# A change to a kernel

A Trainium2 kernel in Tile. Each change is traced through the code before it is run; then its result is given, and at the end why.

## The inputs

From the reference program:

~~~python
D_MODEL = 2048
BATCH = 1
SEQ = 512
DEPTH = 1
CHUNK = 64
Q_BLOCK = 128
EPS = 1e-6
CONV_WIDTH = 1024
CONV_K = 3
MLA_HEADS = 16
Q_LORA = 512
KV_LORA = 512
QK_NOPE = 128
QK_ROPE = 64
V_HEAD = 128
MLA_WIDTH = MLA_HEADS * V_HEAD
ROPE_THETA = 10000.0
MEM_TOKENS = 256
MEM_HEADS = 4
MEM_HEAD_DIM = 256
MEM_WIDTH = MEM_HEADS * MEM_HEAD_DIM
IN_SPLITS = (
    CONV_WIDTH, CONV_WIDTH, CONV_WIDTH, CONV_WIDTH,
    Q_LORA, KV_LORA, QK_ROPE, MLA_WIDTH,
    MEM_WIDTH, MEM_WIDTH,
    D_MODEL, D_MODEL, D_MODEL,
)
IN_WIDTH = sum(IN_SPLITS)
kernel_name = "hybrid_conv_mla_memory_block"
_drawn_inputs = setup_inputs
def setup_inputs(seed: int = 0) -> dict:
    key = jax.random.key(seed)
    ks = jax.random.split(key, 24)
    f32 = jnp.float32
    def w(k, shape, fan_in):
        return jax.random.normal(k, shape, f32) * (fan_in ** -0.5)
    def gain(k, shape):
        return 1.0 + 0.02 * jax.random.normal(k, shape, f32)
    x = jax.random.normal(ks[0], (BATCH, SEQ, D_MODEL), f32)
    offsets = jax.random.randint(ks[1], (BATCH, 1), 0, 64, dtype=jnp.int32) * CHUNK
    positions = (offsets + jnp.arange(SEQ, dtype=jnp.int32)[None, :]).astype(jnp.int32)
    mem = jax.random.normal(ks[2], (BATCH, MEM_TOKENS, D_MODEL), f32)
    L = DEPTH
    return {
        "x": x,
        "positions": positions,
        "mem": mem,
        "norm_g": gain(ks[3], (L, D_MODEL)),
        "w_in": w(ks[4], (L, D_MODEL, IN_WIDTH), D_MODEL),
        "conv_w": w(ks[5], (L, CONV_K, CONV_WIDTH), CONV_K),
        "w_conv_out": w(ks[6], (L, CONV_WIDTH, D_MODEL), CONV_WIDTH),
        "mla_q_norm_g": gain(ks[7], (L, Q_LORA)),
        "w_uq": w(ks[8], (L, Q_LORA, MLA_HEADS * (QK_NOPE + QK_ROPE)), Q_LORA),
        "mla_kv_norm_g": gain(ks[9], (L, KV_LORA)),
        "w_ukv": w(ks[10], (L, KV_LORA, MLA_HEADS * (QK_NOPE + V_HEAD)), KV_LORA),
        "mla_qn_nope_g": gain(ks[11], (L, QK_NOPE)),
        "mla_qn_rope_g": gain(ks[12], (L, QK_ROPE)),
        "mla_kn_nope_g": gain(ks[13], (L, QK_NOPE)),
        "mla_kn_rope_g": gain(ks[14], (L, QK_ROPE)),
        "w_mla_out": w(ks[15], (L, MLA_WIDTH, D_MODEL), MLA_WIDTH),
        "mem_norm_g": gain(ks[16], (L, D_MODEL)),
        "w_mem_kv": w(ks[17], (L, D_MODEL, 2 * MEM_WIDTH), D_MODEL),
        "mem_qn_g": gain(ks[18], (L, MEM_HEAD_DIM)),
        "mem_kn_g": gain(ks[19], (L, MEM_HEAD_DIM)),
        "w_mem_out": w(ks[20], (L, MEM_WIDTH, D_MODEL), MEM_WIDTH),
        "w_o": w(ks[21], (L, D_MODEL, D_MODEL), D_MODEL),
    }
def setup_inputs(seed=0):
    import zlib
    import numpy as np
    out = dict(_drawn_inputs(seed))
    spreads = {}
    factors = {'norm_g': 4.709,
     'mla_q_norm_g': 42.467,
     'mla_kv_norm_g': 50.678,
     'mla_qn_nope_g': 48.624,
     'mla_qn_rope_g': 64.0,
     'mla_kn_nope_g': 49.142,
     'mla_kn_rope_g': 64.0,
     'mem_norm_g': 43.198,
     'mem_qn_g': 44.11,
     'mem_kn_g': 46.175}
    for name, (base, spread) in spreads.items():
        noise = np.random.default_rng([zlib.crc32(name.encode()), seed]).standard_normal(out[name].shape)
        drawn = base * np.exp(spread * noise) if base else spread * noise
        out[name] = __import__('jax').numpy.asarray(drawn.astype(out[name].dtype))
    for name, factor in factors.items():
        out[name] = (out[name] * factor).astype(out[name].dtype)
    return out
~~~

## The kernel

This version passes the check below. Parts that the changes do not touch are left out, as marked.

~~~python
from collections import defaultdict
from contextlib import ExitStack
import numpy as np
import concourse.bacc as bacc
import concourse.bass as bass
import concourse.tile as tile
from concourse import mybir
from concourse.bass_utils import run_bass_kernel_spmd
F32 = mybir.dt.float32
F32R = mybir.dt.float32r
I32 = mybir.dt.int32
AF = mybir.ActivationFunctionType
ALU = mybir.AluOpType
AX = mybir.AxisListType
P = 128
S = 512
D = 2048
KB = D // P
NTB = S // P
HS = S // 2
M = 256
EPS = 1e-6
HEADS = 16
NG = HEADS // 2
MLA_SCALE = float(np.float32(192) ** np.float32(-0.5))
MEM_SCALE = 1.0 / 16.0
NEG = -1e30
MAGIC = 12582912.0
KC = 2
ORDER_FIRST = "ppppp0p0p0p1p1p0p1"
ORDER = "pp0Lppp01pp01pp01p"
ORDER_LAST = "0p0p1pLp0p1p0p1p1"
LOAD_X = (6, 7, 8, 9, 10, 11, 12, 13)
MAKE_H = 17
LINE = 512
SMALL_FILL = 16
TOP_FILL = 120
G_NORM, G_MEM, G_Q, G_KV, G_QN, G_KN, G_MQ, G_MK, G_CONV, G_END = (
    0, 16, 32, 36, 40, 41, 42, 44, 46, 70)
def parts_of(value, bits, n):
    out = []
    for _ in range(n):
        if value == 0.0:
            out.append(0.0)
            continue
        e = int(np.floor(np.log2(value)))
        q = 2.0 ** (e - bits + 1)
        part = np.floor(value / q) * q
        out.append(float(part))
        value -= part
    return out
def r32(ap):
    return ap.bitcast(F32)
class Lines:
    def __init__(self, pool, small, name):
        self.pool, self.small, self.name = pool, small, name
    def tile(self, shape, dtype, name, tag=None, **kw):
        n = 4 * int(np.prod(shape[1:]))
        if n < LINE:
            return self.small.tile(shape, dtype, name=name, tag=tag or f"{self.name}_{name}",
                                   bufs=4 if tag else 1)
        if n % LINE:
            assert len(shape) == 2
            full = [shape[0], -(-n // LINE) * LINE // 4]
            return self.pool.tile(full, dtype, name=name, tag=tag or name, **kw)[:, :shape[1]]
        return self.pool.tile(shape, dtype, name=name, tag=tag or name, **kw)
def body(ctx, tc, a, out):
    nc = tc.nc
    act, vec, pool = nc.scalar, nc.vector, nc.gpsimd
    small = ctx.enter_context(tc.tile_pool(name="small", bufs=1))
    def open_pool(name, side="left", bufs=1):
        es = ExitStack()
        p = es.enter_context(tc.tile_pool(name=name, bufs=bufs, side=side, reuse_waits="tile"))
        return Lines(p, small, name), es.close
    const = Lines(ctx.enter_context(tc.tile_pool(name="const", bufs=1)), small, "const")
    wpool = Lines(ctx.enter_context(tc.tile_pool(name="wts", bufs=2)), small, "wts")
    small.tile([P, SMALL_FILL], F32, name="fill")
    top = ctx.enter_context(tc.tile_pool(name="top", bufs=1, side="right"))
    top.tile([P, TOP_FILL], F32, name="topfill")
    dram = ctx.enter_context(tc.tile_pool(name="dram", bufs=1, space=bass.MemoryType.DRAM))
    psum = ctx.enter_context(tc.tile_pool(name="ps", bufs=4, space=bass.MemoryType.PSUM))
    ctx.enter_context(tc.manual_schedule(engines={mybir.EngineType.SP}))
    def bank(tag):
        return psum.tile([P, 512], F32, tag=tag, name=tag)
    def split(src, hi, lo, g=None):
        act.activation(hi, src, AF.Copy, scale=1.0 if g is None else g)
        if g is None:
            vec.tensor_tensor(out=lo, in0=src, in1=r32(hi), op=ALU.subtract)
        else:
            vec.scalar_tensor_tensor(out=lo, in0=src, scalar=g, in1=r32(hi),
                                     op0=ALU.mult, op1=ALU.subtract)
    def load_w(src, n, cut=False):
        raw = wpool.tile([P, KC, 512], F32, tag="raw", name="raw", bufs=4)
        raw = raw.rearrange("p k n -> p (k n)")[:, :KC * n]
        step = n if cut else KC * n
        for c in range(0, KC * n, step):
            nc.sync.dma_start(raw[:, c:c + step], src[:, c:c + step])
        return raw
    def weights(raw, n, cut=False):
        hi = wpool.tile([P, KC, 512], F32R, tag="whi", name="whi")
        lo = wpool.tile([P, KC, 512], F32R, tag="wlo", name="wlo")
        hi = hi.rearrange("p k n -> p (k n)")[:, :KC * n]
        lo = lo.rearrange("p k n -> p (k n)")[:, :KC * n]
        step = n if cut else KC * n
        for c in range(0, KC * n, step):
            cols = slice(c, c + step)
            act.activation(hi[:, cols], raw[:, cols], AF.Copy)
            vec.tensor_tensor(out=lo[:, cols], in0=raw[:, cols], in1=r32(hi[:, cols]), op=ALU.subtract)
        return (hi.rearrange("p (k n) -> p k n", k=KC), lo.rearrange("p (k n) -> p k n", k=KC))
    def mm3(o, s, m, start, stop, shared=False):
        nc.tensor.matmul(o, lhsT=s[0], rhs=m[0], start=start, stop=False, skip_group_check=shared)
        nc.tensor.matmul(o, lhsT=s[0], rhs=m[1], start=False, stop=False, skip_group_check=shared)
        nc.tensor.matmul(o, lhsT=s[1], rhs=m[0], start=False, stop=stop, skip_group_check=shared)
# ... lines 114 to 118 left out
    def dense_steps(banks, src, n, xT, mode, before=None, nk=None, fine=False, cut=False, ahead=()):
# ... lines 120 to 145 left out
        r = p.tile([P, 8], F32, tag="rs_r", name="rs_r", bufs=4)[:, :n] if out is None else out
# ... lines 147 to 149 left out
    def transpose4(src, tag="aux"):
# ... lines 151 to 173 left out
    def add_squares(c, t, acc):
        sq = acc
# ... lines 176 to 178 left out
        if c:
            vec.tensor_tensor(out=acc, in0=acc, in1=sq, op=ALU.add)
# ... lines 181 to 190 left out
    def memory_scale():
        b = bank("aux")
# ... lines 193 to 211 left out
    def make_hT():
        b = bank("aux")
# ... lines 214 to 234 left out
    for grp in range(4):
        banks = [bank("acc") for _ in range(2)]
# ... lines 237 to 247 left out
        if grp < 2:
# ... lines 249 to 260 left out
            for f2 in range(2):
                b = bank("aux")
# ... lines 263 to 351 left out
    def tokens_to_features(rows, p, name, gcol):
        res = [block()[1] for _ in range(4)]
        for f in range(4):
            b = transpose4([t[:, f * P:(f + 1) * P] for t in rows])
            split(b, *res[f], g(gcol + f))
        return res
# ... lines 358 to 364 left out
    def run(*gens):
        for it in gens:
            if it is not None:
                next(it, None)
    crow, css, kscale = [], [], []
    banks = [bank("acc") for _ in range(NTB)]
# ... lines 371 to 384 left out
    banks = [bank("aux") for _ in range(NTB)]
# ... lines 386 to 418 left out
    banks_q = [bank("acc") for _ in range(NTB)]
    queries = latent(banks_q, a["w_cq"], 512, "F")
    qe = pc.tile([P, NTB], F32, name="qe")
    def query_latent():
        acc = None
        for f, b in enumerate(banks_q):
# ... lines 425 to 427 left out
            if acc is None:
                acc = sq
            else:
                pool.tensor_tensor(out=acc, in0=acc, in1=sq, op=ALU.add)
        b = bank("aux")
        for i in range(NTB):
            nc.tensor.matmul(b[:, i:i + 1], lhsT=acc[:, i * P:(i + 1) * P], rhs=one, start=True, stop=True)
# ... lines 435 to 440 left out
    def project(grp, res, vbank):
        vs = []
        kn = pa.tile([P, NTB, 2, P], F32, tag="kn", name="kn", bufs=2)
        res.extend([kn, vs])
        banks = [bank(vbank) for _ in range(NTB)]
        yield from dense_steps(banks, a["w_ukv"][grp], 512, ckT, "T", fine=grp > 0)
        for i, b in enumerate(banks):
            bv = b.rearrange("p (h d) -> p h d", h=2)
            sq = pa.tile([P, 384], F32, tag="sq", name="sq", bufs=2)
            ss = pa.tile([P, 4], F32, tag="ss", name="ss", bufs=2)
            sv = sq[:, :256].rearrange("p (h d) -> p h d", h=2)
            act.activation(sv, bv[:, :, :P], AF.Square)
            vec.tensor_reduce(out=ss[:, 0:2], in_=sv, op=ALU.add, axis=AX.X)
            r = rstd_of(ss[:, 0:2], 2, 1.0 / P, pa, kscale[i][1])
            vh = pa.tile([P, 2, P], F32R, tag="vh", name="vh", bufs=8)
            vl = pa.tile([P, 2, P], F32R, tag="vl", name="vl", bufs=8)
            split(bv[:, :, P:], vh, vl, kscale[i][0])
            vs.append((vh, vl))
            for h in range(2):
                act.activation(kn[:, i, h], bv[:, h, :P], AF.Copy, scale=r[:, h:h + 1])
        yield
        qn = pp.tile([P, NTB, 2, P], F32, tag="qn", name="qn", bufs=2)
        qt = pp.tile([P, NTB, 2, 64], F32, tag="qt", name="qt")
        qa = pp.tile([P, NTB, 2, 64], F32, tag="qa", name="qa")
        qb = pp.tile([P, NTB, 2, 64], F32, tag="qb", name="qb")
        qd = pp.tile([P, NTB, 2, 64], F32, tag="qd", name="qd", bufs=2)
        res.extend([qn, qd])
        banks = [bank("acc") for _ in range(NTB)]
        yield from dense_steps(banks, a["w_uq"][grp], 384, cqT, "T", fine=grp > 0)
        for i, b in enumerate(banks):
            sq = pa.tile([P, 384], F32, tag="sq", name="sq", bufs=2)
            ss = pa.tile([P, 4], F32, tag="ss", name="ss", bufs=2)
            act.activation(sq, b[:, :384], AF.Square)
            sv = sq.rearrange("p (h d) -> p h d", h=2)
            bv = b[:, :384].rearrange("p (h d) -> p h d", h=2)
            vec.tensor_reduce(out=ss[:, 0:2], in_=sv[:, :, :P], op=ALU.add, axis=AX.X)
            vec.tensor_reduce(out=ss[:, 2:4], in_=sv[:, :, P:], op=ALU.add, axis=AX.X)
            vec.tensor_tensor(out=ss, in0=ss, in1=invd, op=ALU.mult)
            r = rstd_of(ss, 4, 1.0, pa, qe[:, i:i + 1])
            vec.tensor_tensor(out=qn[:, i], in0=bv[:, :, :P],
                              in1=r[:, 0:2].unsqueeze(2).to_broadcast([P, 2, P]), op=ALU.mult)
            vec.tensor_tensor(out=qt[:, i], in0=bv[:, :, P:],
                              in1=r[:, 2:4].unsqueeze(2).to_broadcast([P, 2, 64]), op=ALU.mult)
        rotate(vec, qt, qa, qb, cosq.unsqueeze(2).to_broadcast([P, NTB, 2, 64]),
               sinq.unsqueeze(2).to_broadcast([P, NTB, 2, 64]))
        vec.tensor_tensor(out=qd, in0=qa, in1=qb, op=ALU.add)
    res0 = []
    first = project(0, res0, "aux")
    run(queries, first, queries, first, queries, queries)
    run(queries, queries, queries, queries, queries)
    query_latent()
    run(first)
# ... lines 493 to 499 left out
    run(first, first, first)
# ... lines 501 to 506 left out
    def attend(head, h, qrb, kn, vs, qn, qd):
        def feat(src, tag, gcol):
            b = transpose4(src)
            hi = pa.tile([P, S], F32R, tag=tag + "h", name=tag + "h", bufs=2)
            lo = pa.tile([P, S], F32R, tag=tag + "l", name=tag + "l", bufs=2)
            split(b, hi, lo, g(gcol))
            return hi, lo
        kT = feat([kn[:, i, h] for i in range(NTB)], "kT", G_KN)
        qT = feat([qn[:, i, h] for i in range(NTB)], "qT", G_QN)
        if h == 0:
            b = transpose4([qd[:, i].rearrange("p a b -> p (a b)") for i in range(NTB)])
            for own, other in ((slice(0, 64), slice(64, P)), (slice(64, P), slice(0, 64))):
                t = pa.tile([P, S], F32R, tag="qr", name="qr", bufs=2)
                act.activation(t[own], b[own], AF.Copy)
                vec.tensor_tensor(out=t[other], in0=b[own], in1=r32(t[own]), op=ALU.subtract)
                qrb.append(t)
        qr = qrb[h]
        yield
        ps = []
        for i in range(NTB):
            w = P * (i + 1)
            n = max(w, 256)
            cols = slice(i * P, (i + 1) * P)
            sb = bank("aux")
            nc.tensor.matmul(sb[:, :n], lhsT=qT[0][:, cols], rhs=kT[0][:, :n], start=True, stop=False)
            nc.tensor.matmul(sb[:, :n], lhsT=qT[0][:, cols], rhs=kT[1][:, :n], start=False, stop=False)
            nc.tensor.matmul(sb[:, :n], lhsT=qT[1][:, cols], rhs=kT[0][:, :n], start=False, stop=False)
            nc.tensor.matmul(sb[:, :n], lhsT=qr[:, cols], rhs=krh[:, :n], start=False, stop=False)
            nc.tensor.matmul(sb[:, :n], lhsT=qr[:, cols], rhs=krl[:, :n], start=False, stop=True)
            s = pa.tile([P, w], F32, tag=f"s{i}", name=f"s{i}")
            mx = pa.tile([P, 1], F32, tag="mx", name="mx", bufs=4)
            vec.tensor_tensor_reduce(out=s, in0=sb[:, :w], in1=mask[:, S - w:], op0=ALU.add, op1=ALU.min,
                                     scale=-MLA_SCALE, scalar=3e38, accum_out=mx)
            sm = pa.tile([P, 1], F32, tag="sm", name="sm", bufs=4)
            act.activation(s, s, AF.Exp, scale=-1.0, bias=mx, accum_out=sm)
            ri = pa.tile([P, 1], F32, tag="ri", name="ri", bufs=4)
            vec.reciprocal(ri, sm)
            act.activation(s, s, AF.Copy, scale=ri)
            ps.append(s)
        yield
        pts = []
        for j in range(NTB):
            b = bank("aux")
            for i in range(j, NTB):
                nc.tensor.transpose(out=b[:, i * P:(i + 1) * P], in_=ps[i][:, j * P:(j + 1) * P], identity=ident)
            q0 = j * P
            if j < 3:
                hi = pa.tile([P, S - q0], F32R, tag=f"pth{j}", name=f"pth{j}", bufs=2)
                lo = pa.tile([P, S - q0], F32R, tag=f"ptl{j}", name=f"ptl{j}", bufs=2)
                split(b[:, q0:], hi, lo)
            else:
                hi, lo = pt3[head % 2]
                split(b[:, q0:], hi[:, P:], lo[:, P:])
                q0 = 256
            pts.append((q0, hi, lo))
        yield
        yb = bank("aux")
        for j, (q0, hi, lo) in enumerate(pts):
            mm3(yb[:, q0:], (vs[j][0][:, h], vs[j][1][:, h]), (hi, lo), j == 0, j == NTB - 1)
        y = pa.tile([P, S], F32, tag="y", name="y", bufs=2)
        act.activation(y, yb, AF.Copy)
        (nc.gpsimd if head >= HEADS - 4 else nc.scalar).dma_start(ydram[head], y)
    hT = [None] * KB
    late_blocks = {}
    xt = {}
    def reload(k):
        if k < 8:
            t, hT[k] = block()
        else:
            t = late_blocks[k]
            hT[k] = (t[:, 0], t[:, 1])
        xt[k] = t
        nc.sync.dma_start(r32(t), hdram[k])
    def mem_query_steps(grp, banks):
        return dense_steps(banks, a["w_memq"][grp], 512, hT, "F", before=reload2 if grp == 0 else None,
                           fine=grp == 0, ahead=(4, 5, 6, 7) if grp == 0 else ())
    prev = [None, None]
    late = None
    def reload2(c):
        for k in (2 * c, 2 * c + 1):
            reload(k)
    for grp in range(NG):
        if grp == 0:
# ... lines 590 to 596 stand in the diff
                pass
            late = a1
        qrb = []
        prev = [attend(2 * grp + h, h, qrb, *res) for h in range(2)]
    banks_m = [bank("acc") for _ in range(NTB)]
    pj = mem_query_steps(0, banks_m)
    a0, a1 = prev
    run(*[{"p": pj, "L": late, "0": a0, "1": a1}[c] for c in ORDER_LAST])
    close_p()
    close_a()
    close_c()
    pht, close_ht = open_pool("ht2", "right")
    for k in (15, 14, 11, 10, 9, 8, 13, 12):
        late_blocks[k] = pht.tile([P, 2, S], F32R, name=f"hU{k}")
    for _ in pj:
        pass
    class Chunk:
        def __init__(self, us, prep, mm, lead=2, pre=None):
            self.us, self.prep, self.mm, self.pre, self.done = us, prep, mm, pre, []
            self.lead, self.first = lead, 3
            self.index = len(plan)
            plan.append(self)
    plan, at, phases = [], defaultdict(list), defaultdict(list)
    todo, spare, force, patient = [], [], set(), set()
    now, seq = [-3], [0]
    def later(delay, us, fn):
        seq[0] += 1
        todo.append((now[0] + delay, seq[0], us, fn))
    room_of = {"y": 4, "r0": 1, "r1": 1, "m": 8}
    used = defaultdict(int)
    def when(c, tag, fn):
        def hook():
            if used[tag] >= room_of[tag]:
                when(now[0] + 1, tag, fn)
            else:
                used[tag] += 1
                fn()
        at[c].append(hook)
    def in_turn(tag, loads):
        def hook():
            while loads and loads[0][0] <= now[0] and used[tag] < room_of[tag]:
                used[tag] += 1
                loads.pop(0)[1]()
            if loads:
                at[max(loads[0][0], now[0] + 1)].append(hook)
        at[loads[0][0]].append(hook)
    raws_free = ["W"] * 4
    def take_raw(kind=None, name="raw", dtype=F32):
        k = raws_free[0] if kind is None else kind
        raws_free.remove(k)
        if k == "W":
            return k, wpool.tile([P, KC, 512], dtype, tag="raw", name=name, bufs=4)
        return k, psw.tile([P, KC, 512], dtype, tag="raw", name=name, bufs=6)
    def when_raw(c, n, kind, fn):
        def hook():
            if len(raws_free if kind is None else [k for k in raws_free if k == kind]) < n:
                when_raw(now[0] + 1, n, kind, fn)
            else:
                fn()
        at[c].append(hook)
    def freed(tag, n=1):
        used[tag] -= n
        assert used[tag] >= 0, tag
    def drive():
        n, npre, nprep, room = len(plan), 0, 0, 0.0
        for c in range(-3, n + 6):
            now[0] = c
            for fn in at.pop(c, ()):
                fn()
            us = plan[c].us if 0 <= c < n else 2.9
            room = min(room, 0.0) + us * (1.08 if c in patient else 1.0)
            while npre < n and npre - plan[npre].first <= c:
                if plan[npre].pre is not None:
                    plan[npre].pre()
                    room -= 1.22
                npre += 1
            while nprep < n and nprep - plan[nprep].lead <= c:
                plan[nprep].prep()
                room -= 1.22
                nprep += 1
            for fn in phases.pop(c, ()):
                fn()
# ... lines 679 to 719 left out
    def next_tag():
        tags[0] += 1
        return ("aux", "acc")[tags[0] % 2], ("acc", "aux")[tags[0] % 2]
    def plain_group(src, nch, kc, n, xs, early=4, lead=2, tag=None, mode="F", turn=True):
        banks = []
        first = len(plan)
        for c in range(nch):
# ... lines 727 to 736 left out
            def mm(hold=hold, c=c):
                if c == 0:
                    t = tag or (next_tag()[0] if turn else ("aux", "acc")[tags[0] % 2])
# ... lines 740 to 992 left out
    HEADS_IN = ("acc", "aux")
# ... lines 994 to 1061 left out
        hd, (grp, h) = heads[head], divmod(head, 2)
# ... lines 1063 to 1086 left out
    _, banks_q = plain_group(a["w_memq"][1], 8, KC, 512, lambda k: hT[k], lead=1, tag="aux")
# ... lines 1088 to 1103 left out
    first, banks_z0 = plain_group(a["w_memz"][0], 8, KC, 512, lambda k: hT[k], lead=1, tag="acc")
    attention(1, first)
    def switch():
# ... lines 1107 to 1112 left out
        pres, close_r = open_pool("res", "left")
# ... lines 1114 to 1321 left out
    for grp in range(4):
        block_group(a["w_mlaz"][grp], tx, mlaz_group(grp, len(plan)))
    for grp in range(4):
        block_group(a["w_gconv"][grp], tx, gate_group(16 + 4 * grp))
    for n, nm in ((0, "w_gmem"), (2, "w_gmla")):
        for grp in range(2):
# ... lines 1328 to 1364 left out
        for grp in range(4):
# ... lines 1366 to 1375 left out
        by = dict(by=len(plan) + (j - 12) // 2) if j >= 12 else {}
# ... lines 1377 to 1427 left out
    for grp in range(2):
# ... lines 1429 to 1451 left out
    def turn_sums(n):
# ... lines 1453 to 1460 left out
        def turn():
            t = ("aux", "acc")[(tags[0] + 1) % 2]
# ... lines 1463 to 1484 left out
    def out_group(grp, early):
# ... lines 1486 to 1493 left out
        def results(name, o, i0, i1):
# ... lines 1495 to 1497 left out
            def add(a0, a1, tb):
                vec.tensor_tensor(out=o(tb) if inx else y(tb), in0=a0(tb), in1=a1(tb), op=ALU.add)
# ... lines 1500 to 1620 left out
~~~

## The check

Each version is built for the chip and then run in the instruction-level simulator with its race detector on. The run must end, and the outputs must be finite and agree with the reference within bounds. A version can fail by a data race, a semaphore race, a deadlock, NaN or inf, wrong values, a read of memory that it has not written, or a refusal by the build. The simulator fills memory that was never written with NaN and refuses most reads of bytes that still belong to an earlier tile. Tile gives a tile its slot at its first write; tiles of one tag take their slots in the order in which the code first writes them, while other ready work may be reordered; a deadlock over slots is found when the kernel is built.

## Change 1, to the kernel above

~~~diff
--- before.py
+++ after.py
@@ -590,7 +590,7 @@
             res = res0
         else:
             res = []
-            pj = project(grp, res, "aux" if grp == 1 else "acc")
+            pj = project(grp, res, "aux" if grp < 3 else "acc")
             a0, a1 = prev
             run(*[{"p": pj, "L": late, "0": a0, "1": a1}[c] for c in (ORDER_FIRST if grp == 1 else ORDER)])
             for _ in pj:
~~~

### Trace

1. The diff has one hunk. In the group loop, `"aux" if grp == 1 else "acc"` becomes `"aux" if grp < 3 else "acc"`. Groups 0 and 1 keep their values (group 0 uses `res0`). Only group 2 changes: the four PSUM banks of its key/value projection move from tag `acc` to tag `aux`. Shapes, indices and DMAs stay as they were.

2. Space and legality. `psum` has `bufs=4`, and the printed tags are `aux` and `acc`, each tile being `[P, 512]` F32, one 2 KiB bank. That is 4 + 4 = 8 banks before and after, so no space is added. Operands are still PSUM reads by ScalarE and VectorE, and the matmuls still write one bank each.

3. Order of the steps. Group 1 runs `ORDER_FIRST`, "ppppp0p0p0p1p1p0p1": five projection steps come before any attention step. Group 2 runs `ORDER`, "pp0Lppp01pp01pp01p": two projection steps, then head 2's first step, then `late`, then three projection steps. The body of `dense_steps` is left out. Group 0's unfine projection is advanced 2 + 1 + 3 times, which fits two chunks (four feature blocks over `KC = 2`), a drain, two chunks and a last drain. The ten p's of `ORDER` fit four fine steps, a drain, four fine steps and a drain. So "pp" is the first chunk, which starts all four banks, and the drain is the fifth p.

4. Is it already a fault that head 2's transposes in `aux` come between "pp" and the drain? They need an `aux` slot while four projection tiles hold all four. Work that is ready may be reordered, so the second chunk's matmuls, which write banks already held, can go ahead of them. Waiting here is harmless provided the drain can itself run without anything later in the `aux` order. That proviso is the question to test.

5. What does group 2's drain need? For each bank it writes `ss` and `sq`, and the two buffers of `sq` are recycled inside the drain. It writes `kn` with `bufs=2`: group 2 takes group 0's slot, whose readers are the first steps of heads 0 and 1, both run in `ORDER_FIRST`. That one closes. It also writes `vh = pa.tile([P, 2, P], F32R, tag="vh", name="vh", bufs=8)` and `vl` likewise. Four are made per group: group 0 takes slots 0 to 3, group 1 slots 4 to 7, and group 2 needs slots 0 to 3 again.

6. Who reads group 0's `vh` last? `mm3(yb[:, q0:], (vs[j][0][:, h], vs[j][1][:, h]), ...)` in the fourth step of heads 0 and 1. `ORDER_FIRST` holds "0" four times, so head 0 is finished in group 1's run. It holds "1" three times, so head 1 has done features, scores and transposes but not `yb`. After that run, `late = a1` keeps head 1, and its fourth step is the "L" of group 2's `ORDER`.

7. What does that step need? `yb = bank("aux")`. Its first write comes in code order after the four projection tiles of "pp" and after head 2's transposes. Tiles of one tag are first written in code order, so `yb` cannot overtake them. The four slots belong to the projection banks, and bank i is released only after all its readers, including `split(bv[:, :, P:], vh, vl, kscale[i][0])`.

8. Closing the chain for i = 0: that split writes `vh`, which needs group 0's slot 0. The slot is free only after head 1's `yb` matmul with j = 0. That matmul needs an `aux` slot, which needs a projection bank released, which needs the split. Banks 1 to 3 need slots 1 to 3, held by the same `yb`. No reordering of ready work helps, since none of these is ready.

9. Why does group 1 on `aux` escape? Its `vh` tiles take slots 4 to 7, unused so far, and `late` is None. Group 2 on `acc` escapes because `yb` then finds an `aux` slot without waiting on the drain. From group 3 on the tag is still `acc`.

10. Weighing. The only open point is the hidden body of `dense_steps`: if fewer than four banks were started in "pp", some slot might remain, though head 2's transposes also stand in that order. The step counts point to a whole chunk. No data hazard is added, because Tile orders bank reuse. The forecast is a cycle over slots between tag `aux` and tags `vh`/`vl` in group 2, found when the kernel is built.

Verdict before the run: it deadlocks (chance of passing: 6 in 100).

### Result

The version deadlocked.

~~~text
DeadlockException: Deadlock detected!
Tile aux_2797 (needed by I-2798, InstMatmult from kernel.py::153) is waiting for a slot of tag 'aux' (without tag= or offset=, a tile's tag is its name) of pool 'ps' (bufs=4); all of that tag's slots are held by aux_2763, aux_2764, aux_2765, aux_2766.
Tile vh_2880 (needed by I-2882, InstActivation from kernel.py::86) is waiting for a slot of tag 'vh' (without tag= or offset=, a tile's tag is its name) of pool 'mla' (bufs=8); all of that tag's slots are held by vh_2103, vh_2117, vh_2131, vh_2145, vh_2362, vh_2376, vh_2390, vh_2404.
Tile acc_3252 (needed by I-3262, InstMatmult from kernel.py::111) is waiting for a slot of tag 'acc' (without tag= or offset=, a tile's tag is its name) of pool 'ps' (bufs=4); all of that tag's slots are held by acc_3007, acc_3008, acc_3009, acc_3010.
Tile rs_r_3206 (needed by I-3208, InstTensorTensor from kernel.py::148) is waiting for a slot of tag 'rs_r' (without tag= or offset=, a tile's tag is its name) of pool 'small' (bufs=4); all of that tag's slots are held by rs_r_2877, rs_r_2891, rs_r_2905, rs_r_2919.
Tile whi_3502 (needed by I-3504, InstActivation from kernel.py::107) is waiting for a slot of tag 'whi' (without tag= or offset=, a tile's tag is its name) of pool 'wts' (bufs=2); all of that tag's slots are held by whi_3258, whi_3333.
Tile raw_3989 (needed by I-3990, InstDMACopy from kernel.py::97) is waiting for a slot of tag 'raw' (without tag= or offset=, a tile's tag is its name) of pool 'wts' (bufs=4); all of that tag's slots are held by raw_3500, raw_3614, raw_3745, raw_3820.
If the tiles on a line above must be live at the same time, raise bufs= for their tag or give some of them another tag.
  line 1617, in kernel: with tile.TileContext(nc, schedule_with_timeline_sim=True) as tc, ExitStack() as ctx:
~~~

## Trying a fix

Steps 7 and 8 found this cycle: aux_2763 to aux_2766 block aux_2797, head 2's transpose; vh_2880 needs vh_2103, which head 1's later `yb` must release. `yb` must precede the projection banks in `aux` order; moving "L" first needs no more space, unlike larger `vh`/`vl` counts.

~~~diff
--- before.py
+++ after.py
@@ -29,5 +29,5 @@
 KC = 2
 ORDER_FIRST = "ppppp0p0p0p1p1p0p1"
-ORDER = "pp0Lppp01pp01pp01p"
+ORDER = "Lpp0ppp01pp01pp01p"
 ORDER_LAST = "0p0p1pLp0p1p0p1p1"
 LOAD_X = (6, 7, 8, 9, 10, 11, 12, 13)
~~~

Head 1's `yb` now comes before group 2's banks and depends only on earlier steps, so slots 0 to 3 of `vh` and `vl` come free and the drain can run. Head 2's transposes still wait for that drain, but ready matmuls passed them in the failing run. Groups 3 to 7 also finish the late head earlier, on tiles already made. Step counts and space stay the same; a hidden tag order is the remaining risk. Chance of passing: 90 in 100.

The patched version passed the check.

The run confirms that group 2 can keep `aux` once head 1's last step precedes its projection; the patched version was not run on a chip. It does not show which groups need the new order: `ORDER` serves groups 2 to 7, and groups 3 to 7 stay on `acc`. The patch cures the fault and moves that step in the code from between the steps of a projection to before its first step. A fourth "1" ending `ORDER_FIRST` is another place, untested.

## Why change 1 failed

The deciding rule, that tiles of one tag are first written in code order, comes from the check's statement; the message shows the held slots. Its `acc`, `rs_r`, `whi` and `raw` lines are likely followers. Before the change, group 2's key/value projection stood on `acc`, so the pending `yb` did not wait on the drain for its bank.

On a chip. The build stops while the instructions are being ordered, so no program exists and nothing reaches a chip.

The trace in hindsight. Steps 5 to 8 decided it. Steps 3 and 10 rested on the left-out body of `dense_steps`; the message settles the doubt over the banks, since four `aux` tiles hold the tag while another waits. It does not prove which step is the drain. The passing run bears out step 4: head 2's transposes may wait for the drain harmlessly once the drain can run, for in the patched version they still stand after "pp".

To carry over. When tiles move to a tag that interleaved work also uses, check whether their release needs buffers, such as `vh`, that are freed only by a step whose own tile comes later in that same tag, with no slot left for it.
